# A change to a kernel

A Trainium2 kernel in raw Bass. Each change is traced through the code before it is run; then its result is given, and at the end why.

## The inputs

From the reference program:

~~~python
D_MODEL = 1024
BATCH = 1
SEQ = 256
DEPTH = 2
DEC_BATCH = 8
DEC_SEQ = 4
PAST_LEN = 2048
PAGE_SIZE = 128
N_A_LAYERS = (DEPTH + 1) // 2
N_B_LAYERS = DEPTH // 2
N_VRES = max(N_B_LAYERS - 1, 0)
CHUNK = 128
A_WIDTH = 2 * D_MODEL
A_GROUPS = 8
A_GROUP_DIM = A_WIDTH // A_GROUPS
HEAD_DIM = 64
N_HEADS = D_MODEL // HEAD_DIM
LORA_W = 64
LORA_A = 64
LORA_V = 32
LORA_G = 160
D_FF = 2816
N_EXPERTS = 8
TOP_K = 2
RMS_EPS = 1e-6
LN_EPS = 1e-5
GN_EPS = 64e-5
kernel_name = "gmlp_chunk_rwkv7_hybrid_step"
~~~

The reference program's inputs, by name, type and shape:

~~~text
x_prompt: float32 [1, 256, 1024]
x_sample: float32 [8, 4, 1024]
state_shift: float32 [1, 8, 1024]
state_wkv: float32 [1, 8, 16, 64, 64]
norm_mix_g: float32 [2, 1024]
norm_ffn_g: float32 [2, 1024]
norm_out_g: float32 [1024]
a_w_in: float32 [1, 1024, 4096]
a_b_in: float32 [1, 4096]
a_ln_g: float32 [1, 2048]
a_ln_b: float32 [1, 2048]
a_w_s: float32 [1, 8, 128, 128]
a_b_s: float32 [1, 8, 128]
a_w_out: float32 [1, 2048, 1024]
b_mu: float32 [1, 6, 1024]
b_w_rkv: float32 [1, 3, 1024, 1024]
b_w0: float32 [1, 1024]
b_w1: float32 [1, 1024, 64]
b_w2: float32 [1, 64, 1024]
b_a0: float32 [1, 1024]
b_a1: float32 [1, 1024, 64]
b_a2: float32 [1, 64, 1024]
b_v0: float32 [0, 1024]
b_v1: float32 [0, 1024, 32]
b_v2: float32 [0, 32, 1024]
b_g1: float32 [1, 1024, 160]
b_g2: float32 [1, 160, 1024]
b_k_k: float32 [1, 1024]
b_k_a: float32 [1, 1024]
b_r_k: float32 [1, 16, 64]
b_lnx_g: float32 [1, 1024]
b_lnx_b: float32 [1, 1024]
b_w_out: float32 [1, 1024, 1024]
f_w_gate: float32 [1, 1024, 2816]
f_w_up: float32 [1, 1024, 2816]
f_w_down: float32 [1, 2816, 1024]
m_router: float32 [1, 1024, 8]
m_w_gate: float32 [1, 8, 1024, 2816]
m_w_up: float32 [1, 8, 1024, 2816]
m_w_down: float32 [1, 8, 2816, 1024]
~~~

## The kernel

This version passes the check below. Parts that the changes do not touch are left out, as marked.

~~~python
from contextlib import ExitStack
import concourse.bass as bass
from concourse import mybir
ALU = mybir.AluOpType
ACT = mybir.ActivationFunctionType
AX_X = mybir.AxisListType.X
F32 = mybir.dt.float32
F32R = mybir.dt.float32r
I32 = mybir.dt.int32
U32 = mybir.dt.uint32
P = 128
D, DC = 1024, 8
NP_, NB, NS = 256, 8, 4
SMP = NB * NS
T = NP_ + SMP
TILES = ((0, 128), (128, 128), (256, 32))
AW, AC = 2048, 16
G = 8
FF, FC = 2816, 22
H, HD = 16, 64
LW, LG = 64, 160
E_, CAP = 8, 96
# ... lines 23 to 26 left out
SLOT = 2048
RING = 4
MRING = 8
ARENA = 49328
# ... lines 31 to 34 left out
def trunk_kernel(nc, a, out):
    with ExitStack() as ctx:
        def sb(name, shape, dt=F32):
            return ctx.enter_context(nc.sbuf_tensor(name, shape, dt))
        def sem(name):
            return ctx.enter_context(nc.semaphore(name))
        banks = [ctx.enter_context(nc.psum_tensor(f"bank{i}", [P, 512], F32)) for i in range(8)]
# ... lines 42 to 46 left out
        ones = sb("ones", [P, P])
# ... lines 48 to 51 left out
        with nc.sbuf_tensor("arena", [P, ARENA], F32) as arena:
            pass
        with ExitStack() as ff:
            def sbf(name, shape, dt=F32R):
                return ff.enter_context(nc.sbuf_tensor(name, shape, dt))
# ... lines 57 to 63 left out
        with ExitStack() as first:
            def sba(name, shape, dt=F32R):
                return first.enter_context(nc.sbuf_tensor(name, shape, dt))
# ... lines 67 to 75 left out
        with ExitStack() as second:
            def sbb(name, shape, dt=F32R):
                return second.enter_context(nc.sbuf_tensor(name, shape, dt))
# ... lines 79 to 84 left out
        with ExitStack() as third:
            third.enter_context(nc.sbuf_tensor("skip_f", [P, 19712], F32))
            vP = third.enter_context(nc.sbuf_tensor("vP", [P, AC, T], F32))
        with ExitStack() as fourth:
            def sbd(name, shape, dt=F32R):
                return fourth.enter_context(nc.sbuf_tensor(name, shape, dt))
            sbd("skip_h", [P, RING * SLOT + 2 * DC * T], F32)
            xvL, xkL, xkH = [sbd(name, [P, DC, T]) for name in ("xvL", "xkL", "xkH")]
# ... lines 93 to 98 stand in the diff
        hH, hL = [sb(name, [P, FC, CAP], F32R) for name in ("hH", "hL")]
        with nc.sbuf_tensor("ytk", [P, 3, 2, D], F32) as ytk:
            pass
        rows2 = sb("xrow", [P, 2, D])
        xrow = rows2[0:CAP]
        xgH, xgL = [sb(name, [P, DC, 2 * CAP], F32R) for name in ("xgH", "xgL")]
        ytk_rest = sb("ytk_rest", [P, 4 * D - 4 * DC * CAP])
        emem = sb("emem", [P, 1024])
        xtk = sb("xtk", [P, 3, D])
        yS = sb("yS", [P, D])
        sgE = sb("sgE", [P, 512])[0:CAP]
# ... lines 110 to 115 stand in the diff
            v = (arena if mem is None else mem)[0:parts, off:off + n]
            return v.rearrange(pattern, **kw) if pattern else v
        def tokens(off, chunks=DC):
            return view(off, chunks * T, "p (c t) -> p c t", c=chunks)
        def slot(i, pattern, parts=P, n=SLOT, off=0, **kw):
            return view(i * SLOT + off, n, pattern, parts=parts, **kw)
        B = [RING * SLOT + DC * T * k for k in range(10)]
        TOK = B[9] + DC * T
# ... lines 124 to 172 left out
        XT = view(B[0], 2 * D, "p (i h t) -> p i h t", i=2, h=H)
        X = view(B[0] + 2048, D, "p (h t) -> p h t", h=H)
# ... lines 175 to 199 left out
        W1q = view(CHN + 4096, 512, parts=2 * SMP)
        Qs = view(CHN + 4608, 256, "p (q r t) -> p q r t", q=4, r=2)
        XTq, Xq, T1q = [view(B[0] + 4352 + 512 * k, 512, "p (h t) -> p h t", parts=2 * SMP, h=H) for k in range(3)]
        SB = slice(SMP, 2 * SMP)
        wkvo = view(CHN + 1024 + 4 * T, 512, "p (c j) -> p c j", c=DC)
        def eview(off, n, pattern=None, parts=P, **kw):
            return view(off, n, pattern, parts=parts, mem=emem, **kw)
        tri = eview(0, P)
        slots_i = eview(128, CAP)
        exp_i = eview(224, E_)
        rbase = 256
# ... lines 211 to 218 stand in the diff
        pk = eview(rbase + 308, 6, "p (i k) -> p i k", i=3)
        pk1, pk2, pk3 = [eview(rbase + 316 + 8 * k, 6, "p (i k) -> p i k", i=3) for k in range(3)]
        ci = eview(rbase + 340, 6, "p (i k) -> p i k", i=3).bitcast(I32)
        ixi = eview(rbase + 348, E_).bitcast(I32)
# ... lines 223 to 232 stand in the diff
        psel = eview(rbase + 368, 48, "p (i k e) -> p i k e", i=3, k=2)
        S = {}
        for name in """const pool_order vec_in x_in wsS_in vec_ready tr_ready xt_ready sq_ready
            norm_sum rms_ready rinv_ready h_ready f_hi f_lo f_xh f_xl bias_lo sq_sum gr_ready ws_tr ws_copied ws_masked z_ready gelu_done
# ... lines 237 to 242 left out
            gn_root gn_add g_ready yg_ready wo_ready r_const edge_rows r_logit r_chain r_exp r_sel r_pos r_most x0_rows x0_high
# ... lines 244 to 284 left out
        piece([(lambda s: slot(s, None, n=D), a["b_g2"][0, 0:P]),
               (lambda s: slot(s, None, parts=LG - P, n=D, off=D), a["b_g2"][0, P:LG])], "g_ready", DC)
        w = a["b_w_out"][0].rearrange("(k p) n -> p k n", p=P)
        for q in range(4):
            piece([(lambda s: slot(s, "p (k n) -> p k n", k=DC), w[:, :, 256 * q:256 * q + 256])],
                  "wo_ready", 2 * q + 2)
        sums, arrival = [0] * RING, []
        for n, (loads, _, _) in enumerate(pieces):
            sums[n % RING] += 16 * len(loads)
            arrival.append(sums[n % RING])
# ... lines 295 to 300 stand in the diff
            return ("ffu_ready" if n % 2 else "ffg_ready", n - n % 2 + 2) if n < 22 else ("fd_ready", n - 21)
        def norm_pe(k, sq):
            nc.tensor.wait_ge(S["sq_sum"], (DC - 2) * k)
            nc.tensor.matmul(banks[6][:, 0:T], ones[:, :], sq[:, 0, :], start=True, stop=False)
            nc.tensor.wait_ge(S["sq_ready"], DC * k)
            nc.tensor.matmul(banks[6][:, 0:T], ones[:, :], sq[:, DC - 1, :], start=False, stop=True) \
                .then_inc(S["norm_sum"], 1)
        def norm_add(k, sq):
            for c in range(1, DC - 1):
                nc.gpsimd.wait_ge(S["sq_ready"], DC * (k - 1) + c + 1)
                if c > 1:
                    nc.gpsimd.wait_ge(S["sq_sum"], (DC - 2) * (k - 1) + c - 1)
                nc.gpsimd.tensor_tensor(sq[:, 0, :], sq[:, 0, :], sq[:, c, :], ALU.add).then_inc(S["sq_sum"], 1)
# ... lines 314 to 320 left out
        def norm_act(k, sq):
# ... lines 322 to 327 left out
            nc.scalar.activation(rinv[:, :], rt[:, :], ACT.Exp, scale=-0.5).then_inc(S["rinv_ready"], 1)
        def norm_dve(k, gain, dst):
            nc.vector.wait_ge(S["rinv_ready"], k)
# ... lines 331 to 396 left out
        def eslot(g):
            return (g + RING) % MRING
        def hslot(g):
            return (g + 2) % HRING
        def expert_load(sp, rd, g):
            e, i = g // EPIECES, g % EPIECES
            if i < 20:
                w = a["m_w_up" if i % 4 >= 2 else "m_w_gate"][0, e].rearrange("(k p) n -> p k n", p=P)
                src = w[:, 4 * (i % 2):4 * (i % 2) + 4, 512 * (i // 4):512 * (i // 4) + 512]
                dst = ering[:, eslot(g), :].rearrange("p (k n) -> p k n", k=4)
            elif i < 22:
                w = a["m_w_up" if i == 21 else "m_w_gate"][0, e].rearrange("(k p) n -> p k n", p=P)
                src = w[:, :, 2560:FF]
                dst = ering[:, eslot(g), :].rearrange("p (k n) -> p k n", k=DC)
            else:
                src = a["m_w_down"][0].rearrange("e (r k p) n -> (e r) p k n", k=2, p=P)[e * 11 + (i - 22)]
                dst = ering[:, eslot(g), :].rearrange("p (k n) -> p k n", k=2)
# ... lines 414 to 424 left out
        ROWS_AT = (5, 6, 7, 0, 1, 3)
        FIRST_AT = (2, 6, 7, 5)
        def main(rd):
            return isinstance(rd, int)
        def hrows(h2):
            return slice(64 * h2, 64 * h2 + 64)
        def bc(ap, axis, shape):
            return ap.unsqueeze(axis).to_broadcast(shape)
        def vec_rows(eng, lo, hi):
            at = 0
            for name, n in VEC_ROWS:
                src = a[name]
# ... lines 437 to 446 left out
        def _(sp):
# ... lines 448 to 475 left out
            for p in range(DC):
                rows = a["state_wkv"][0, :, 2 * p:2 * p + 2].rearrange("(q x) h i j -> x i q h j", x=2)
# ... lines 478 to 480 left out
            for st in steps:
# ... lines 482 to 487 left out
                if st[0] == "q_st":
                    p = st[1]
                    q_wait(sp, "q_so", p)
                    rows = out["wkv_sample"][0, :, 2 * p:2 * p + 2].rearrange("(q x) h i j -> x i q h j", x=2)
# ... lines 492 to 503 left out
            def e_round(rd):
                for g in range(ALL):
                    if g > EPIECES and g % EPIECES == 12:
                        y_store(rd, g // EPIECES - 1)
                    if main(rd) and g == RING:
                        sp.wait_ge(S["wo_ready"], DC)
                    if main(rd) and g == 18:
                        rows_store()
                    expert_load(sp, rd, g)
                if not main(rd):
                    y_store(rd, E_ - 1)
# ... lines 515 to 518 left out
            def store(i):
                n = TILES[i][1]
                dst = out["y_sample"].rearrange("b t d -> (b t) d") if i == 2 else out["y_prompt"][0, P * i:P * i + P, :]
# ... lines 522 to 542 left out
        def _(pool):
            g = nc.gpsimd
            count = [0]
            def step(ins):
                count[0] += 1
                ins.then_inc(S["pool_order"], 1)
                pool.wait_ge(S["pool_order"], count[0])
# ... lines 550 to 582 left out
            for mk, width, ch in ((mskW, P, CH), (mskS[0:SMP], SMP, NS)):
# ... lines 584 to 588 left out
                for m in range(width // SMP if width == P else 2):
                    step(g.affine_select(out=v4[:, m], in_=v4[:, m], compare_op=ALU.is_ge, fill=0.0,
                                         base=0, pattern=[[-ch, width // ch], [0, ch]], channel_multiplier=1))
# ... lines 592 to 614 left out
            g.tensor_tensor(wa_mu.rearrange("p k (i n) -> p k i n", i=2), wa.rearrange("p k (i n) -> p k i n", i=2),
                            bc(mu_wa, 3, [P, DC, 2, LW]), ALU.mult).then_inc(S["masks"], 1)
# ... lines 617 to 620 left out
            g.tensor_copy(XT, bc(id64, 1, [P, 2 * H, 64]).rearrange("p (i h) t -> p i h t", i=2)).then_inc(S["masks"], 1)
            pool.wait_ge(S["masks"], 3)
            g.tensor_copy(XTq[SB], bc(id64[SB, SMP:2 * SMP], 1, [SMP, H, SMP])).then_inc(S["masks"], 1)
            def key_blocks(p):
                kk = Kk[0:2 * SMP, 2, P * p:P * p + P].rearrange("p (x j) -> p x j", x=2)
                g.tensor_tensor(KBx[:, p % 2], bc(kk, 2, [2 * SMP, 2, NB, HD]),
                                bc(bmask.unsqueeze(1), 3, [2 * SMP, 2, NB, HD]), ALU.mult).then_inc(S["q_pool"], 1)
# ... lines 628 to 630 left out
            for c in range(DC):
                g.tensor_scalar(bonT[:, c, :], bonT[:, c, :], vcol("b_lnx_b", c), None, ALU.add).then_inc(S["gn_add"], 1)
# ... lines 633 to 650 left out
            step(g.affine_select(out=tri, in_=tri, compare_op=ALU.is_gt, fill=0.0, base=0,
                                 pattern=[[1, P]], channel_multiplier=-1))
            g.iota(slots_i, pattern=[[1, CAP]], base=0, channel_multiplier=0,
                   allow_small_or_imprecise_dtypes=True).then_inc(S["r_const"], 1)
            g.iota(exp_i, pattern=[[1, E_]], base=0, channel_multiplier=0,
                   allow_small_or_imprecise_dtypes=True).then_inc(S["r_const"], 1)
            g.memset(chosen, 0.0).then_inc(S["r_const"], 1)
            g.memset(place, 0.0).then_inc(S["r_const"], 1)
            for i in range(3):
                g.iota(tokid[:, i:i + 1], pattern=[[0, 1]], base=P * i, channel_multiplier=1,
# ... lines 661 to 666 stand in the diff
            g.tensor_tensor(router, router, bc(gain3, 2, [P, DC, E_]), ALU.mult).then_inc(S["r_const"], 1)
            step(g.memset(yS[0:1, :], 0.0))
            for e in (LAST, E_):
                pool.dma_start(Dy[CAP * e:CAP * e + 1, :], yS[0:1, :]).then_inc(S["edge_rows"], 16)
            pool.dma_start(outg[:, :], a["norm_out_g"].rearrange("(o n) -> o n", o=1).to_broadcast([P, D])) \
                .then_inc(S["edge_rows"], 16)
            for c in range(DC):
                pool.wait_ge(S["r_chain"], c + 1)
# ... lines 675 to 681 stand in the diff
                for e in range(0 if rd else 1, E_):
                    pool.wait_ge(S["e_it"], rd * E_ + e)
                    if rd or e >= 2:
                        pool.wait_ge(S["e_xtr"], rd * 2 * E_ + 2 * (e - 1))
                    g.indirect_dma_start(out=xrow[:, e % 2, :], out_offset=None, in_=Dh[:, :],
                                         in_offset=bass.IndirectOffsetOnAxis(ap=ixi[0:CAP, e:e + 1], axis=0)) \
                        .then_inc(S["e_rows"], 16)
                pool.wait_ge(S["c_idx"], rd + 1)
                if rd:
                    pool.wait_ge(S["e_yout"], rd * 16 * E_ + 16 * LAST)
                    pool.wait_ge(S["e_piece"], rd * ALL + ALL)
                else:
                    pool.wait_ge(S["e_yout"], 16 * LAST)
                    pool.wait_ge(S["e_xtr"], 2 * E_)
                rows = (E_ if rd else LAST) * CAP + 1
                for i, (_, n) in enumerate(TILES):
                    for k in range(2):
                        dst = ytk[0:n, i, k, :] if rd else got[(2 * i + k) % 3][0:n, :]
                        if not rd and 2 * i + k >= 1:
                            pool.wait_ge(S["c_in"], 16 * (2 * i + k))
                        if not rd and 2 * i + k >= 3:
                            pool.wait_ge(S["c_add"], 2 * i + k - 2)
                        g.indirect_dma_start(out=dst, out_offset=None, in_=Dy[0:rows, :],
                                             in_offset=bass.IndirectOffsetOnAxis(ap=ci[0:n, i, k:k + 1], axis=0)) \
                            .then_inc(S["c_in"], 16)
            e_round(0)
            pool.wait_ge(S["r_most"], 2)
# ... lines 709 to 713 left out
        def _(act):
# ... lines 715 to 730 left out
            def a_w_high(n):
# ... lines 732 to 735 left out
                nc.scalar.activation(inW[n % 3], a_raw(n), ACT.Copy).then_inc(S["f_hi"], 1)
# ... lines 737 to 754 left out
            for g_ in range(32):
                act.wait_ge(S["z_ready"], g_ + 1)
                c = (g_ + 16) % 32
                dst = uT[:, c, :] if c < 16 else vT[:, c - 16, :]
# ... lines 759 to 841 left out
            def decay_rate(n):
                act.wait_ge(S["lo2_ready"], n + 1)
                dst, name = (aT, "b_a0") if n % 2 else (dT, "b_w0")
# ... lines 845 to 849 left out
            for n in range(16):
                act.wait_ge(S["kvr_ready"], n + 1)
                dst = (kT[:, n % 8, :], vfT[:, n % 8, :])[n // 8]
# ... lines 853 to 879 left out
            for n in range(18):
                act.wait_ge(S["tk_tr"], n + 1)
                m, i, q = n // 6, n % 6 // 2, n % 2
                rows = TILES[i][1]
                dst = Kk[SB, 2] if (m, i) == (1, 2) else tok[0:rows, (0, 2, 1)[m], i]
                s_.activation(dst[:, 512 * q:512 * q + 512], banks[4 + n % 2][0:rows, :], ACT.Copy).then_inc(S["tk_act"], 1)
            for st in steps:
                k = st[0]
                if k == "x0":
                    i = st[1]
                    for x in range(2):
                        for f in range(2):
                            act.wait_ge(S["xt_tr"], 2 * i + f + 1)
                            dst = XT[:, i, 8 * f:8 * f + 8, :] if x else X[:, 8 * f:8 * f + 8, :]
# ... lines 894 to 938 left out
                elif k == "q_w1":
                    q_wait(act, "q_w1", st[1])
                    s_.activation(W1q[SB], banks[7][SB, :], ACT.Copy).then_inc(S["q_act"], 1)
                elif k == "q_u":
                    g_ = st[1]
                    q_wait(act, "q_u", g_)
                    s_.activation(Vk[SB, 2, 512 * g_:512 * g_ + 512], banks[7][SB, :], ACT.Copy).then_inc(S["q_act"], 1)
                elif k == "q_st":
                    p = st[1]
                    q_wait(act, "q_st", p)
                    s_.activation(nat[p], banks[6 if p in (0, 1, 2, 4, 6) else 7][:, :].rearrange("p (q h j) -> p q h j", q=NB // 2, h=2),
                                  ACT.Copy).then_inc(S["q_act"], 1)
# ... lines 951 to 961 left out
                elif k == "state":
                    act.wait_ge(S["end_tr"], 3)
                    s_.activation(wkvo, banks[6][:, :].rearrange("p (c j) -> p c j", c=DC), ACT.Copy).then_inc(S["end_rows"], 1)
# ... lines 965 to 970 left out
            def e_w_high(rd, g):
                act.wait_ge(landed[eslot(g)], dense[eslot(g)] + rd * (16 * ALL // MRING) + 16 * (g // MRING + 1))
                if not (main(rd) and g < HRING):
                    act.wait_ge(S["e_piece"], rd * ALL + (g - HRING + 1))
                s_.activation(wH[:, hslot(g), :], ering[:, eslot(g), :], ACT.Copy).then_inc(S["e_hi"], 1)
            def e_x_high(rd, e):
                for j in range(2):
                    act.wait_ge(S["e_xtr"], rd * 2 * E_ + (2 * e + j + 1))
                    s_.activation(xgH[:, 4 * j:4 * j + 4, CAP * (e % 2):CAP * (e % 2) + CAP],
                                  banks[2 + j][:, 0:4 * CAP].rearrange("p (c s) -> p c s", c=4),
                                  ACT.Copy).then_inc(S["e_xga"], 1)
            def e_result(rd, e):
                act.wait_ge(S["e_piece"], rd * ALL + (e + 1) * EPIECES)
                if not main(rd) or e:
                    act.wait_ge(S["e_yout"], rd * 16 * E_ + 16 * e - (0 if main(rd) else 16))
# ... lines 986 to 1008 stand in the diff
                              scale=1.0 / D).then_inc(S["rms_ready"], 1)
# ... lines 1010 to 1023 stand in the diff
                    e_w_high(rd, 0)
                    e_w_high(rd, 1)
                    e_x_high(rd, 0)
                for g in range(ALL):
                    e, i = g // EPIECES, g % EPIECES
                    if i == 0 and e:
                        e_result(rd, e - 1)
                    if i in SILU_AT:
                        q = SILU_AT.index(i)
                        act.wait_ge(S["e_piece"], rd * ALL + g)
                        if not main(rd) or 6 * e + q:
                            act.wait_ge(S["e_he"], rd * 6 * E_ + (6 * e + q))
                        w = 512 if q < 5 else 256
                        s_.activation(sgE[:, 0:w], banks[0][0:CAP, 0:w], ACT.Silu).then_inc(S["e_sg"], 1)
                    if i in HID_AT:
                        q = HID_AT.index(i)
                        nb = 4 if q < 5 else 2
                        act.wait_ge(S["e_htr"], rd * 6 * E_ + (6 * e + q + 1))
                        s_.activation(hH[:, 4 * q:4 * q + nb, :], banks[6 + q % 2][:, 0:nb * CAP]
                                      .rearrange("p (j s) -> p j s", j=nb), ACT.Copy).then_inc(S["e_hh"], 1)
                    if i == 27 and e < E_ - 1:
                        e_x_high(rd, e + 1)
                    if main(rd) and e == LAST and i == 10:
                        act.wait_ge(S["last_sx"], 4)
                        s_.activation(SwT, banks[2][0:CAP, 0:T], ACT.Copy).then_inc(S["last_sx"], 1)
                    if main(rd) and e == LAST and i == 24:
                        s_.activation(w7[:, 2, 0:1], eps[:, 0:1], ACT.Sqrt)
                        act.wait_ge(S["e_yout"], 16 * LAST)
                    if g + 2 < ALL and not (main(rd) and g == 0):
                        e_w_high(rd, g + 2)
                if not main(rd):
                    e_result(rd, E_ - 1)
            e_round(0)
            def last_evict():
                act.wait_ge(S["last_sx"], 6)
                s_.activation(yS[0:CAP, 0:512], banks[4][0:CAP, :], ACT.Copy).then_inc(S["e_ya"], 1)
                act.wait_ge(S["e_piece"], ALL)
                s_.activation(yS[0:CAP, 512:1024], banks[5][0:CAP, :], ACT.Copy).then_inc(S["e_yd"], 1)
# ... lines 1062 to 1073 left out
            with act.Else():
                act.wait_ge(S["last_sx"], 6)
                s_.activation(yS[0:CAP, 0:512], banks[4][0:CAP, :], ACT.Copy).then_inc(S["e_ya"], 1)
# ... lines 1077 to 1099 left out
        def _(dve):
# ... lines 1101 to 1204 left out
                    v.tensor_tensor(vL[:, c - 1, :], vP[:, c - 1, :], vH[:, c - 1, :].bitcast(F32), ALU.subtract).then_inc(S["f_xl"], 1)
# ... lines 1206 to 1365 left out
            for st in steps:
# ... lines 1367 to 1382 left out
                elif k == "xl":
                    _, i, m = st
                    for x in range(0 if m < 5 else 1, 2):
                        for f in range(2):
                            dve.wait_ge(S["x_ready"], x_count(i, m, f, x))
                            dst = XT[:, i, 8 * f:8 * f + 8, :] if x else X[:, 8 * f:8 * f + 8, :]
# ... lines 1389 to 1404 left out
                elif k == "s":
# ... lines 1406 to 1408 left out
                    if c:
                        dve.wait_ge(S["s_scaled"], c)
                        v.tensor_tensor(St[:, (c + 1) % 2], bank, St[:, (c + 1) % 2], ALU.add).then_inc(S["s_done"], 1)
                    else:
                        v.tensor_copy(St[:, 1], bank).then_inc(S["s_done"], 1)
                elif k == "q_score":
                    g_ = st[1]
                    q_wait(dve, "q_score", g_)
                    for h2 in range(2):
                        v.tensor_tensor(MSq[:, 8 * g_ + h2:8 * g_ + 8:2],
                                        banks[6 + h2][0:2 * SMP, 0:256].rearrange("p (q r t) -> p q r t", q=4, r=2),
                                        bc(mskS, 1, [2 * SMP, 4, 2, SMP]), ALU.mult).then_inc(S["q_dve"], 1)
# ... lines 1421 to 1429 left out
                elif k == "q_y":
                    g_ = st[1]
                    q_wait(dve, "q_y", g_)
                    v.tensor_tensor(yT[:, 4 * g_:4 * g_ + 4, NP_:T], banks[7][:, 0:128].rearrange("p (q t) -> p q t", q=4),
                                    Qs[:, :, 1, :], ALU.add).then_inc(S["q_dve"], 1)
                elif k == "gm":
                    c = st[1]
                    dve.wait_ge(S["gn_mean"], c + 1)
                    v.scalar_tensor_tensor(out=yT[:, c, :], in0=banks[2 + c % 2][:, 0:T], scalar=-1.0 / HD, in1=yT[:, c, :],
                                           op0=ALU.mult, op1=ALU.add).then_inc(S["gn_yc"], 1)
# ... lines 1440 to 1442 left out
                elif k == "gate":
# ... lines 1444 to 1447 left out
                    dve.wait_ge(S["g_ready"], c + 1)
                    v.tensor_tensor(yT[:, c, :], banks[c % 4][:, 0:T], yT[:, c, :], ALU.mult).then_inc(S["yg_ready"], 1)
            def e_w_low(rd, g):
# ... lines 1451 to 1461 stand in the diff
                ins.then_inc(S["r_chain"], 1)
            def steps_done():
                dve.wait_ge(S["r_chain"], chain[0])
# ... lines 1465 to 1505 stand in the diff
                elif not main(rd) or e > 2:
                    dve.wait_ge(S["e_ix"], rd * E_ + (e - 2))
                o = CAP * (e % 2)
                for i, (_, n) in enumerate(TILES):
                    v.tensor_scalar(Sx[0:n, i, o:o + CAP], slots_i[0:n, :], place[0:n, i, e:e + 1],
                                    chosen[0:n, i, e:e + 1], ALU.is_equal, ALU.mult).then_inc(S["e_sx"], 1)
# ... lines 1512 to 1520 stand in the diff
                    o = CAP * (e % 2)
                    v.tensor_tensor(xgL[:, 4 * j:4 * j + 4, o:o + CAP],
                                    banks[2 + j][:, 0:4 * CAP].rearrange("p (c s) -> p c s", c=4),
                                    xgH[:, 4 * j:4 * j + 4, o:o + CAP].bitcast(F32), ALU.subtract).then_inc(S["e_xgd"], 1)
# ... lines 1525 to 1531 left out
            def c_index(rd):
                base = 0 if main(rd) else rd * 4 + 1
                trash = (LAST if main(rd) else E_) * CAP
                v.tensor_scalar(pk1, pk, 0.0, None, ALU.is_ge).then_inc(S["c_chain"], 1)
                dve.wait_ge(S["c_chain"], base + 1)
                v.scalar_tensor_tensor(out=pk2, in0=pk, scalar=float(CAP), in1=pk1, op0=ALU.is_lt, op1=ALU.mult) \
                    .then_inc(S["c_chain"], 1)
                v.scalar_tensor_tensor(out=pk3, in0=topf[:, :, 0:2], scalar=float(CAP), in1=pk, op0=ALU.mult,
                                       op1=ALU.add).then_inc(S["c_chain"], 1)
                dve.wait_ge(S["c_chain"], base + 3)
                if main(rd):
                    v.scalar_tensor_tensor(out=pk2, in0=topf[:, :, 0:2], scalar=float(LAST), in1=pk2, op0=ALU.is_lt,
                                           op1=ALU.mult).then_inc(S["c_chain"], 1)
                    dve.wait_ge(S["c_chain"], base + 4)
                v.scalar_tensor_tensor(out=pk1, in0=pk3, scalar=-float(trash), in1=pk2, op0=ALU.add, op1=ALU.mult) \
                    .then_inc(S["c_chain"], 1)
                dve.wait_ge(S["c_chain"], base + (5 if main(rd) else 4))
                v.tensor_scalar(ci, pk1, float(trash), None, ALU.add).then_inc(S["c_idx"], 1)
            def last_slots():
# ... lines 1551 to 1556 left out
                for i, (_, n) in enumerate(TILES):
                    v.tensor_tensor(w7[0:n, 2, i:i + 1], w7[0:n, 0, i:i + 1], w7[0:n, 1, i:i + 1], ALU.add).then_inc(S["o_next"], 1)
# ... lines 1559 to 1562 left out
            def add_got(j):
# ... lines 1564 to 1568 left out
                v.scalar_tensor_tensor(out=xtk[0:n, i, :], in0=got[j % 3][0:n, :], scalar=wts[0:n, i, 3 + k:4 + k],
                                       in1=xtk[0:n, i, :], op0=ALU.mult, op1=ALU.add).then_inc(S["c_add"], 1)
# ... lines 1571 to 1573 left out
            def add_half(hf, i):
                n = TILES[i][1]
                dve.wait_ge(S["last_sx"], (6, 9)[hf] + i + 1)
                v.tensor_tensor(xtk[0:n, i, 512 * hf:512 * hf + 512], banks[(0, 2, 6)[i] + hf][0:n, :],
                                xtk[0:n, i, 512 * hf:512 * hf + 512], ALU.add).then_inc(S["c_add"], 1)
# ... lines 1579 to 1583 left out
            def combine(rd):
                for i, (_, n) in enumerate(TILES):
                    for k in range(2):
# ... lines 1587 to 1589 left out
                        v.scalar_tensor_tensor(out=xtk[0:n, i, :], in0=ytk[0:n, i, k, :], scalar=wts[0:n, i, 3 + k:4 + k],
                                               in1=xtk[0:n, i, :], op0=ALU.mult, op1=ALU.add).then_inc(S["c_add"], 1)
            def weights_chain():
                for i, (_, n) in enumerate(TILES):
                    dve.wait_ge(S["r_exp"], 3)
                    link(v.tensor_scalar(wts[0:n, i, 2:3], wts[0:n, i, 1:2], 1.0, None, ALU.add))
                    link(v.reciprocal(wts[0:n, i, 3:4], wts[0:n, i, 2:3]))
                    link(v.tensor_tensor(wts[0:n, i, 4:5], wts[0:n, i, 1:2], wts[0:n, i, 3:4], ALU.mult))
                    for k in range(2):
                        link(v.scalar_tensor_tensor(out=psel[0:n, i, k, :], in0=exp_i[0:n, :], scalar=topf[0:n, i, k:k + 1],
                                                    in1=place[0:n, i, 0:8], op0=ALU.is_equal, op1=ALU.mult,
                                                    accum_out=pk[0:n, i, k:k + 1]))
            def token_row(i):
                n = TILES[i][1]
                dve.wait_ge(S["h_act"], 6)
# ... lines 1605 to 1617 stand in the diff
                    e_index(rd, 0)
                    e_w_low(rd, 0)
                    e_w_low(rd, 1)
                    e_x_low(rd, 0)
                    c_index(rd)
                for g in range(ALL):
# ... lines 1624 to 1641 left out
                    if i in HID_AT:
# ... lines 1643 to 1645 left out
                        v.tensor_tensor(hL[:, 4 * q:4 * q + nb, :], banks[6 + q % 2][:, 0:nb * CAP]
                                        .rearrange("p (j s) -> p j s", j=nb), hH[:, 4 * q:4 * q + nb, :].bitcast(F32),
                                        ALU.subtract).then_inc(S["e_hl"], 1)
# ... lines 1649 to 1666 left out
            dve.wait_ge(S["edge_rows"], 64)
            with dve.If(dve.value_load(most_i[0:1, 0:1], min_val=0, max_val=T) > CAP):
                add_last(0)
                add_last(1)
                with dve.Fori(0, 2) as ps:
                    dve.wait_ge(S["c_add"], ps * 6 + 12)
                    dve.wait_ge(S["c_in"], ps * 96 + 96)
                    v.tensor_scalar(place, place, float(-CAP), None, ALU.add).then_inc(S["o_next"], 1)
# ... lines 1675 to 1700 left out
        def _(pe):
# ... lines 1702 to 1816 left out
            for n in range(22, FPIECES):
                c, hf = (n - 22) // 2, n % 2
# ... lines 1819 to 1881 left out
            def to_tokens(m):
# ... lines 1883 to 1887 left out
                src = (vfT, BtT, KtT)[m]
                for n in range(6 * m, 6 * m + 6):
# ... lines 1890 to 1892 left out
                    t0, rows = TILES[i]
# ... lines 1894 to 1959 left out
            for st in steps:
# ... lines 1961 to 2251 left out
                elif k == "wo":
# ... lines 2253 to 2259 left out
                    for c in range(4):
                        mm = t.matmul(banks[4 + c][:, 0:T], wo[c // 2][:, k_, P * (c % 2):P * (c % 2) + P], yT[:, k_, :],
                                      start=(k_ == 0), stop=(k_ == DC - 1))
                        if k_ == DC - 1:
                            mm.then_inc(S["wo_ready"], 1)
# ... lines 2265 to 2270 left out
            def row_transposes(n):
                i, q = n % 3, n // 3
                t0, rows = TILES[i]
                pe.wait_ge(S["xt_ready"], 3 * DC + 4 * q + 4)
                for j in range(4):
                    mm = t.transpose(banks[ROWS_AT[n]][0:rows, P * j:P * j + P], xT[:, 4 * q + j, t0:t0 + rows], ident[:, :])
                mm.then_inc(S["h_tr"], 1)
            pe.wait_ge(S["r_const"], 10)
            for q in range(2, 4):
                w = slot(arrived(), "p (k n) -> p k n", k=DC)
                for j in range(2):
# ... lines 2282 to 2285 left out
                    mm.then_inc(S["wo_ready"], 1)
                    if c < DC - 1:
                        row_logits(2 * c - 8)
                        row_logits(2 * c - 7)
                    if c < DC - 1:
# ... lines 2291 to 2297 stand in the diff
                for i, (t0, n) in enumerate(TILES):
# ... lines 2299 to 2320 stand in the diff
                for i, (_, rows) in enumerate(TILES):
# ... lines 2322 to 2338 stand in the diff
                    mm = t.transpose(banks[2 + c // 4][:, CAP * (c % 4):CAP * (c % 4) + CAP],
                                     hS[:, c // 4, P * (c % 4):P * (c % 4) + P] if main(rd) and e == 0 else
                                     xrow[:, e % 2, P * c:P * c + P], ident[0:CAP, 0:CAP])
                    if c % 4 == 3:
                        mm.then_inc(S["e_xtr"], 1)
            def product(dst, lhs, rhs, start, stop):
                for m, (l, r) in enumerate(((0, 0), (0, 1), (1, 0))):
                    mm = t.matmul(dst, lhs[l], rhs[r], start=(start and m == 0), stop=(stop and m == 2),
                                  skip_group_check=True)
# ... lines 2348 to 2378 left out
                down(g, 0, 1)
                return down(g, 1, 1)
            def e_round(rd):
# ... lines 2382 to 2387 stand in the diff
                    if main(rd) and g < 2:
                        pe.wait_ge(S["e_xgd"], g + 1)
                    elif i == 0:
# ... lines 2391 to 2398 left out
                    pe.wait_ge(S["e_lo"], rd * ALL + (g + 1))
# ... lines 2400 to 2425 left out
                    if main(rd) and e == LAST and i == 8:
                        pe.wait_ge(S["last_sx"], 3)
                        for t_, (t0, n) in enumerate(TILES):
                            mm = t.transpose(banks[2][0:CAP, t0:t0 + n], Sx[0:n, t_, 0:CAP], ident[0:n, 0:n])
                        mm.then_inc(S["last_sx"], 1)
# ... lines 2431 to 2438 stand in the diff
OUTS = {"y_prompt": (1, NP_, D), "y_sample": (NB, NS, D), "chunk_v": (1, NB, NS, AW), "shift_prompt": (1, 1, D),
        "wkv_prompt": (1, 1, H, HD, HD), "shift_sample": (1, NB, D), "wkv_sample": (1, NB, H, HD, HD)}
def kernel(**inputs):
# ... lines 2442 to 2456 left out
~~~

## The check

Each version is built for the chip and then run in the instruction-level simulator with its race detector on. The run must end, and the outputs must be finite and agree with the reference within bounds. A version can fail by a data race, a semaphore race, a deadlock, NaN or inf, wrong values, a read of memory that it has not written, or a refusal by the build. The simulator fills memory that was never written with NaN and refuses most reads of bytes that still belong to an earlier tile.

## Change 1, to the kernel above

~~~diff
--- before.py
+++ after.py
@@ -93,6 +93,15 @@
             sbd("skip_i", [P, 5 * DC * T], F32)
             kvW = [sbd(f"kvW{i}", [P, SLOT]) for i in range(3)]
             xvH = sbd("xvH", [P, DC, T])
+        with ExitStack() as fifth:
+            def sbe(name, shape, dt=F32R):
+                return fifth.enter_context(nc.sbuf_tensor(name, shape, dt))
+            sbe("skip_j", [P, 28672], F32)
+            xrH, xrL = sbe("xrH", [P, 2, D]), sbe("xrL", [P, 2, D])
+            sbe("skip_k", [P, 2176], F32)
+            xsH = sbe("xsH", [P, D])[0:SMP]
+            sbe("skip_l", [P, 7168], F32)
+            xsL = sbe("xsL", [P, D])[0:SMP]
         ering = sb("ering", [P, MRING, SLOT])
         wH = sb("wH", [P, HRING, SLOT], F32R)
         wL = sb("wL", [P, HRING, SLOT], F32R)
@@ -110,6 +119,7 @@
         outg = sb("outg", [P, D])
         hS = sb("hS", [P, 2, 512])[0:CAP]
         Sx = sb("Sx", [P, 3, 2 * CAP])
+        Sx0 = sb("Sx0", [P, 3, CAP], F32R)
         Dh = nc.dram_tensor("token_rows", (T, D), F32, kind="Internal").ap()
         Dy = nc.dram_tensor("expert_rows", (E_ * CAP + 1, D), F32, kind="Internal").ap()
         def view(off, n, pattern=None, parts=P, mem=None, **kw):
@@ -211,8 +221,8 @@
         def rt3(k, dt=F32):
             v_ = eview(rbase + 32 * k, 27, "p (i e) -> p i e", i=3)
             return v_ if dt is F32 else v_.bitcast(dt)
-        logit, top, topi, topf = rt3(0), rt3(1), rt3(2, U32), rt3(3)
-        oh1, gate, chosen, place, wts = rt3(4), rt3(5), rt3(6), rt3(7), rt3(8)
+        top, topi, topf = rt3(1), rt3(2, U32), rt3(3)
+        oh1, oh2, chosen, place, wts = rt3(4), rt3(5), rt3(6), rt3(7), rt3(8)
         most = eview(rbase + 300, 2)
         most_i = eview(rbase + 302, 1).bitcast(I32)
         tokid = eview(rbase + 304, 3)
@@ -223,10 +233,11 @@
         ost = eview(rbase + 356, 9, "p (k i) -> p k i", k=3)
         w7 = eview(rbase + 476, 9, "p (k i) -> p k i", k=3)
         ost2 = eview(rbase + 486, 3)
-        lnT, rinvT, first_w = eview(760, 3), eview(764, 3), eview(768, 3)
+        lnT, rinvT, slot_w = eview(760, 3), eview(764, 3), eview(768, 1, parts=CAP)
+        sq3 = tokens(36096)
         gainB = rows2[:, 0, :]
         hrow = (yS[:, :], rows2[:, 1, :], ytk_rest[:, :])
-        r_first = DC + 3 * 5 + 3 + 3 * 5
+        r_first = DC + 3 * 2 + 3 + 1 + 1 + 3 * 5
         SwT = view(CHN + 6848, T, parts=CAP)
         got = (rows2[:, 0, :], rows2[:, 1, :], ytk_rest)
         LAST = E_ - 1
@@ -295,6 +306,7 @@
         dense = sums + [16, 16, 16, 0]
         F_GU, FPIECES = 24, 38
         KV, KV_HI, KV_XH, KV_XL = 65, 78, 46, 54
+        ROW_XH, ROW_XL = KV_XH + 2 * DC, KV_XL + 2 * DC
         def f_words(n):
             return SLOT if n < 22 else 11 * P
         def f_used(n):
@@ -661,6 +673,8 @@
                        allow_small_or_imprecise_dtypes=True).then_inc(S["r_const"], 1)
             g.memset(pk, 0.0).then_inc(S["r_const"], 1)
             g.memset(topf, 0.0).then_inc(S["r_const"], 1)
+            g.memset(top, 0.0).then_inc(S["r_const"], 1)
+            g.memset(topi.bitcast(F32), 0.0).then_inc(S["r_const"], 1)
             pool.wait_ge(S["rows_in"], 64)
             pool.wait_ge(S["vec_ready"], 2)
             gain3 = vec[:, col["norm_ffn_g"] + 8:col["norm_ffn_g"] + 16]
@@ -675,7 +689,12 @@
                 g.tensor_tensor(yT[:, c, :], yT[:, c, :], bonT[:, c, :], ALU.add).then_inc(S["gn_add"], 1)
             q_wait(pool, "q_so", DC - 1)
             pool.dma_start(gainB, a["norm_ffn_g"][1:2, :].to_broadcast([P, D])).then_inc(S["edge_rows"], 16)
-            norm_add(3, tokens(B[9]))
+            norm_add(3, sq3)
+            pool.wait_ge(S["wo_ready"], DC)
+            pool.wait_ge(S["e_hi"], 2)
+            pool.wait_ge(S["e_lo"], 1)
+            g.tensor_tensor(wL[:, hslot(1), :], ering[:, eslot(1), :], wH[:, hslot(1), :].bitcast(F32),
+                            ALU.subtract).then_inc(S["e_lo"], 1)
             pool.wait_ge(S["edge_rows"], 64)
             pool.wait_ge(S["hrow_out"], 48)
             def e_round(rd):
@@ -986,23 +1005,36 @@
                 else:
                     act.wait_ge(S["hrow_out"], 48)
                 s_.activation(yS[0:CAP, 0:512], banks[4][0:CAP, :], ACT.Copy).then_inc(S["e_ya"], 1)
-            def row_evict(n):
+            def row_high(n):
                 act.wait_ge(S["h_tr"], n + 1)
+                i, q = n % 3, n // 3
+                dst = xsH[:, :] if i == 2 else xrH[:, i, :]
+                s_.activation(dst[:, 512 * q:512 * q + 512], banks[ROWS_AT[n]][0:TILES[i][1], :], ACT.Copy) \
+                    .then_inc(S["f_xh"], 1)
+            def row_copy(n):
                 i, q = n % 3, n // 3
                 rows = TILES[i][1]
                 s_.activation(xtk[0:rows, i, 512 * q:512 * q + 512], banks[ROWS_AT[n]][0:rows, :], ACT.Copy) \
                     .then_inc(S["h_act"], 1)
-            sq3 = tokens(B[9])
             for c in range(4):
                 norm_square(3, sq3, c)
             e_w_high(0, 0)
             norm_square(3, sq3, 4)
             e_w_high(0, 1)
             norm_square(3, sq3, 5)
-            row_evict(0)
+            row_high(0)
+            row_copy(0)
+            e_w_high(0, 2)
             norm_square(3, sq3, 6)
-            row_evict(1)
+            row_high(1)
+            row_copy(1)
+            row_high(2)
+            row_copy(2)
             norm_square(3, sq3, 7)
+            for n in range(3, 6):
+                row_high(n)
+            for n in range(3, 6):
+                row_copy(n)
             act.wait_ge(S["norm_sum"], 3)
             for rows, lo, hi in ((P, 0, 2), (SMP, 2, 3)):
                 s_.activation(lnT[0:rows, lo:hi], banks[2][0:rows, lo:hi], ACT.Ln, bias=eps[0:rows, 0:1],
@@ -1010,14 +1042,11 @@
             act.wait_ge(S["rms_ready"], 4)
             for rows, lo, hi in ((P, 0, 2), (SMP, 2, 3)):
                 s_.activation(rinvT[0:rows, lo:hi], lnT[0:rows, lo:hi], ACT.Exp, scale=-0.5).then_inc(S["rinv_ready"], 1)
-            for n in range(2, 6):
-                row_evict(n)
-            act.wait_ge(S["r_sel"], 6)
+            act.wait_ge(S["r_sel"], 2)
             act.wait_ge(S["rinv_ready"], 4)
             for i, (_, n) in enumerate(TILES):
                 s_.activation(wts[0:n, i, 1:2], wts[0:n, i, 0:1], ACT.Exp, scale=rinvT[0:n, i:i + 1]).then_inc(S["r_exp"], 1)
             s_.preload_act_table_set("silu_and_others")
-            e_w_high(0, 2)
             e_x_high(0, 0)
             def e_round(rd):
                 if not main(rd):
@@ -1451,11 +1480,23 @@
                 dve.wait_ge(S["e_hi"], rd * ALL + (g + 1))
                 v.tensor_tensor(wL[:, hslot(g), :], ering[:, eslot(g), :], wH[:, hslot(g), :].bitcast(F32),
                                 ALU.subtract).then_inc(S["e_lo"], 1)
+            def row_low(n):
+                dve.wait_ge(S["f_xh"], ROW_XH + n + 1)
+                i, q = n % 3, n // 3
+                src, dst = (xsH[:, :], xsL[:, :]) if i == 2 else (xrH[:, i, :], xrL[:, i, :])
+                v.tensor_tensor(dst[:, 512 * q:512 * q + 512], banks[ROWS_AT[n]][0:TILES[i][1], :],
+                                src[:, 512 * q:512 * q + 512].bitcast(F32), ALU.subtract).then_inc(S["f_xl"], 1)
             for c in range(DC):
                 if c == 6:
                     e_w_low(0, 0)
                 dve.wait_ge(S["wo_ready"], c + 1)
                 v.tensor_tensor(xT[:, c, :], banks[(c + 4) % 8][:, 0:T], xT[:, c, :], ALU.add).then_inc(S["xt_ready"], 1)
+                if c == 5:
+                    row_low(0)
+                if c == 6:
+                    dve.wait_ge(S["edge_rows"], 64)
+                    row_low(1)
+                    row_low(2)
             chain = [DC]
             def step(ins):
                 chain[0] += 1
@@ -1465,41 +1506,29 @@
             def link(ins):
                 step(ins)
                 steps_done()
-            dve.wait_ge(S["r_const"], 10)
+            dve.wait_ge(S["r_const"], 12)
             dve.wait_ge(S["r_logit"], 1)
             for i, (_, n) in enumerate(TILES):
-                step(v.tensor_copy(logit[0:n, i, 0:8], banks[4][0:n, 8 * i:8 * i + 8]))
+                step(v.max(out=top[0:n, i, 0:8], in_=banks[4][0:n, 8 * i:8 * i + 8]))
             steps_done()
             for i, (_, n) in enumerate(TILES):
-                step(v.max(out=top[0:n, i, 0:8], in_=logit[0:n, i, 0:8]))
+                step(v.max_index(out=topi[0:n, i, 0:8], in_max=top[0:n, i, 0:8], in_values=banks[4][0:n, 8 * i:8 * i + 8]))
             steps_done()
+            link(v.tensor_copy(topf[:, :, 0:2], topi[:, :, 0:2]))
+            for k, dst in ((0, oh1), (1, oh2)):
+                step(v.tensor_tensor(dst[:, :, 0:8], bc(exp_i, 1, [P, 3, E_]), topf[:, :, k:k + 1].to_broadcast([P, 3, E_]),
+                                     ALU.is_equal))
+            steps_done()
+            v.tensor_tensor(chosen[:, :, 0:8], oh1[:, :, 0:8], oh2[:, :, 0:8], ALU.add).then_inc(S["r_sel"], 1)
+            v.tensor_tensor(wts[:, :, 0:1], top[:, :, 1:2], top[:, :, 0:1], ALU.subtract).then_inc(S["r_sel"], 1)
+            row_low(3)
+            row_low(4)
+            dve.wait_ge(S["r_pos"], 1)
+            link(v.tensor_copy(place[:, :, 0:8], banks[4][:, 32:56].rearrange("p (i e) -> p i e", i=3)))
             for i, (_, n) in enumerate(TILES):
-                step(v.max_index(out=topi[0:n, i, 0:8], in_max=top[0:n, i, 0:8], in_values=logit[0:n, i, 0:8]))
-            steps_done()
-            for i, (_, n) in enumerate(TILES):
-                step(v.tensor_copy(topf[0:n, i, 0:2], topi[0:n, i, 0:2]))
-            steps_done()
-            for i, (_, n) in enumerate(TILES):
-                step(v.tensor_scalar(oh1[0:n, i, 0:8], exp_i[0:n, :], topf[0:n, i, 0:1], None, ALU.is_equal))
-            steps_done()
-            for i, (_, n) in enumerate(TILES):
-                v.scalar_tensor_tensor(out=chosen[0:n, i, 0:8], in0=exp_i[0:n, :], scalar=topf[0:n, i, 1:2],
-                                       in1=oh1[0:n, i, 0:8], op0=ALU.is_equal, op1=ALU.add).then_inc(S["r_sel"], 1)
-            for i, (_, n) in enumerate(TILES):
-                v.tensor_tensor(wts[0:n, i, 0:1], top[0:n, i, 1:2], top[0:n, i, 0:1], ALU.subtract).then_inc(S["r_sel"], 1)
-            dve.wait_ge(S["rinv_ready"], 4)
-            dve.wait_ge(S["r_sel"], 3)
-            for i, (_, n) in enumerate(TILES):
-                v.tensor_tensor(first_w[0:n, i:i + 1], chosen[0:n, i, 0:1], rinvT[0:n, i:i + 1], ALU.mult).then_inc(S["r_sel"], 1)
-            e_w_low(0, 1)
-            dve.wait_ge(S["r_pos"], 1)
-            for i, (_, n) in enumerate(TILES):
-                step(v.tensor_copy(place[0:n, i, 0:8], banks[4][0:n, 32 + 8 * i:40 + 8 * i]))
-            steps_done()
-            dve.wait_ge(S["r_sel"], 9)
-            for i, (_, n) in enumerate(TILES):
-                v.tensor_scalar(Sx[0:n, i, 0:CAP], slots_i[0:n, :], place[0:n, i, 0:1], first_w[0:n, i:i + 1],
+                v.tensor_scalar(Sx0[0:n, i, :], slots_i[0:n, :], place[0:n, i, 0:1], chosen[0:n, i, 0:1],
                                 ALU.is_equal, ALU.mult).then_inc(S["e_sx"], 1)
+            row_low(5)
             def e_slots(rd, e):
                 if main(rd) and e == 2:
                     dve.wait_ge(S["e_xtr"], 2)
@@ -1512,9 +1541,6 @@
             def e_index(rd, e):
                 dve.wait_ge(S["e_ix"], rd * E_ + e)
                 v.tensor_copy(ixi[0:CAP, e:e + 1], banks[3][0:CAP, 500:501]).then_inc(S["e_it"], 1)
-            v.reduce_max(most[:, 0:1], banks[4][:, 64:72], AX_X).then_inc(S["r_most"], 1)
-            dve.wait_ge(S["r_most"], 1)
-            v.tensor_copy(most_i, most[:, 0:1]).then_inc(S["r_most"], 1)
             def e_x_low(rd, e):
                 for j in range(2):
                     dve.wait_ge(S["e_xga"], rd * 2 * E_ + (2 * e + j + 1))
@@ -1605,13 +1631,20 @@
                 dve.wait_ge(S["edge_rows"], 64)
                 v.scalar_tensor_tensor(out=hrow[i][0:n, :], in0=xtk[0:n, i, :], scalar=rinvT[0:n, i:i + 1],
                                        in1=gainB[0:n, :], op0=ALU.mult, op1=ALU.mult).then_inc(S["h_dve"], 1)
-            e_w_low(0, 2)
+            dve.wait_ge(S["r_pos"], 2)
+            link(v.tensor_copy(slot_w, banks[2][0:CAP, 16:17]))
             for hf in range(2):
                 dve.wait_ge(S["x0_rows"], hf + 1)
-                dve.wait_ge(S["edge_rows"], 64)
-                v.tensor_tensor(hS[:, hf, :], banks[6 + hf][0:CAP, :],
-                                gainB[0:CAP, 512 * hf:512 * hf + 512], ALU.mult).then_inc(S["x0_high"], 1)
+                v.scalar_tensor_tensor(out=hS[:, hf, :], in0=banks[6 + hf][0:CAP, :], scalar=slot_w,
+                                       in1=gainB[0:CAP, 512 * hf:512 * hf + 512], op0=ALU.mult, op1=ALU.mult) \
+                    .then_inc(S["x0_high"], 1)
             e_x_low(0, 0)
+            dve.wait_ge(S["r_pos"], 3)
+            v.reduce_max(most[:, 0:1], banks[5][:, 64:72], AX_X).then_inc(S["r_most"], 1)
+            dve.wait_ge(S["r_most"], 1)
+            v.tensor_copy(most_i, most[:, 0:1]).then_inc(S["r_most"], 1)
+            dve.wait_ge(S["e_lo"], 2)
+            e_w_low(0, 2)
             def e_round(rd):
                 if not main(rd):
                     e_slots(rd, 0)
@@ -2291,7 +2324,18 @@
                         row_transposes(c - 4)
             row_logits(DC - 2)
             row_logits(DC - 1).then_inc(S["r_logit"], 1)
-            sq3 = tokens(B[9])
+            for n in range(3, 6):
+                row_transposes(n)
+            pe.wait_ge(S["r_sel"], 1)
+            first = True
+            for i, (_, n) in enumerate(TILES):
+                for j in range(i + 1):
+                    nj = TILES[j][1]
+                    lhs = tri[0:n, 0:n] if j == i else ones[0:nj, 0:n]
+                    mm = t.matmul(banks[4][0:n, 32 + 8 * i:40 + 8 * i], lhs, chosen[0:nj, j, 0:8],
+                                  start=first, stop=(j == i), skip_group_check=True)
+                    first = False
+            mm.then_inc(S["r_pos"], 1)
             pe.wait_ge(S["sq_sum"], 3 * (DC - 2))
             pe.wait_ge(S["sq_ready"], 3 * DC)
             for c in (0, DC - 1):
@@ -2299,22 +2343,6 @@
                     mm = t.matmul(banks[2][0:n, i:i + 1], sq3[:, c, t0:t0 + n], ones[:, 0:1],
                                   start=(c == 0 and i == 0), stop=(c > 0), skip_group_check=True)
             mm.then_inc(S["norm_sum"], 1)
-            row_transposes(3)
-            row_transposes(4)
-            pe.wait_ge(S["r_sel"], 3)
-            first = True
-            for i, (_, n) in enumerate(TILES):
-                for j in range(i + 1):
-                    nj = TILES[j][1]
-                    lhs = tri[0:n, 0:n] if j == i else ones[0:nj, 0:n]
-                    t.matmul(banks[4][0:n, 32 + 8 * i:40 + 8 * i], lhs, chosen[0:nj, j, 0:8],
-                             start=first, stop=(j == i), skip_group_check=True)
-                    first = False
-            for j in range(3):
-                nj = TILES[j][1]
-                mm = t.matmul(banks[4][:, 64:72], ones[0:nj, :], chosen[0:nj, j, 0:8], start=False, stop=(j == 2),
-                              skip_group_check=True)
-            mm.then_inc(S["r_pos"], 1)
             def e_index(rd, e):
                 pe.wait_ge(S["e_sx"], rd * 3 * E_ + 3 * (e + 1))
                 o = CAP * (e % 2)
@@ -2322,17 +2350,29 @@
                     mm = t.matmul(banks[3][0:CAP, 500:501], Sx[0:rows, i, o:o + CAP], tokid[0:rows, i:i + 1],
                                   start=(i == 0), stop=(i == 2))
                 mm.then_inc(S["e_ix"], 1)
-            row_transposes(5)
-            pe.wait_ge(S["e_sx"], 3)
+            pe.wait_ge(S["h_act"], 3)
+            pe.wait_ge(S["f_xl"], ROW_XL + 3)
             for hf in range(2):
-                pe.wait_ge(S["h_act"], 3 * hf + 3)
                 for i, (_, n) in enumerate(TILES):
-                    mm = t.matmul(banks[6 + hf][0:CAP, :], Sx[0:n, i, 0:CAP], xtk[0:n, i, 512 * hf:512 * hf + 512],
-                                  start=(i == 0), stop=(i == 2))
+                    if hf == 0:
+                        pe.wait_ge(S["e_sx"], i + 1)
+                    for name, base, src in (("f_xh", ROW_XH, (xrH, xsH)), ("f_xl", ROW_XL, (xrL, xsL))):
+                        pe.wait_ge(S[name], base + 3 * hf + i + 1)
+                        rows = src[1][:, :] if i == 2 else src[0][:, i, :]
+                        mm = t.matmul(banks[6 + hf][0:CAP, :], Sx0[0:n, i, :], rows[:, 512 * hf:512 * hf + 512],
+                                      start=(i == 0 and name == "f_xh"), stop=(i == 2 and name == "f_xl"))
                 mm.then_inc(S["x0_rows"], 1)
+                if hf == 0:
+                    pe.wait_ge(S["rinv_ready"], 4)
+                    for i, (_, n) in enumerate(TILES):
+                        mm = t.matmul(banks[2][0:CAP, 16:17], Sx0[0:n, i, :].bitcast(F32), rinvT[0:n, i:i + 1],
+                                      start=(i == 0), stop=(i == 2))
+                    mm.then_inc(S["r_pos"], 1)
             def e_tokens(rd, e):
                 if not main(rd) or e:
                     pe.wait_ge(S["e_rows"], rd * 16 * E_ + 16 * e)
+                else:
+                    pe.wait_ge(S["h_act"], 6)
                 for c in range(DC):
                     if main(rd) and e == 0 and c % 4 == 0:
                         pe.wait_ge(S["x0_high"], c // 4 + 1)
@@ -2382,6 +2422,11 @@
                 if not main(rd):
                     e_index(rd, 0)
                 e_tokens(rd, 0)
+                if main(rd):
+                    for j in range(3):
+                        nj = TILES[j][1]
+                        mm = t.matmul(banks[5][:, 64:72], ones[0:nj, :], chosen[0:nj, j, 0:8], start=(j == 0), stop=(j == 2))
+                    mm.then_inc(S["r_pos"], 1)
                 for g in range(ALL):
                     e, i = g // EPIECES, g % EPIECES
                     o = CAP * (e % 2)
@@ -2431,8 +2476,8 @@
                 if main(rd):
                     pe.wait_ge(S["e_yd"], E_)
                     last_combine(1)
+            e_round(0)
             pe.wait_ge(S["r_most"], 2)
-            e_round(0)
             with pe.If(pe.value_load(most_i[0:1, 0:1], min_val=0, max_val=T) > CAP):
                 with pe.Fori(0, 2) as ps:
                     e_round(ps + 1)
~~~

### Trace

1. The hunks in order.
 - Arena views: xrH/xrL at word 28672, xsH at 34944, xsL at 43136, ending at 44160.
 - New `Sx0` (F32R, 288 words).
 - `logit`, `gate`, `first_w` go; `oh2`, `slot_w` come; `sq3` moves to 36096; `r_first` is recounted.
 - `ROW_XH`, `ROW_XL` counts are added.
 - Pool: two more `r_const` memsets, and expert piece 1's low part is moved to Pool (`e_lo`).
 - ACT: `row_high` beside `row_copy`, `e_w_high(0, 2)` earlier, `r_sel` 2.
 - DVE: `row_low`; routing reads bank 4 directly; `Sx0`; `most` moves after `e_x_low`.
 - PE: transposes 3 to 5 come first, `r_pos` becomes three counts, x0 uses hi/lo rows, `most` goes to bank 5, and the `r_most` wait goes after `e_round(0)`.

2. Bytes. The arena closes at once, so later `sb` tensors lie over it. If HRING is 3 (its line is left out), wH is 16384..22528 and wL ends at 28672, the figure in `sbe("skip_j", [P, 28672], F32)`. Then hH is 28672..30784, hL ends at 32896, rows2 at 34944, xgH at 36480, xgL at 38016, ytk_rest at 39040, emem at 40064, xtk at 43136, and yS at 44160. So xrH/xrL lie on hH/hL, xsH on xgH, xsL on yS, and sq3 (36096..38400) on xgH, xgL and ytk_rest. All are inside 49328.

3. Can those overlays clash? xsL on yS: Pool zeroes yS and DMAs from it under `edge_rows`. Those two, outg and gainB make 64, and DVE has `dve.wait_ge(S["edge_rows"], 64)` before `row_low(2)`. `token_row` later writes yS, after DVE waited `x0_rows` 2, hence after PE read xsL. `e_x_high` writes xgH after `e_xtr`, which PE posts after its x0 matmuls and norm reads. hH and hL follow the same PE chain. `Sx0`, at about 47296, is written after `r_pos`; older views over those bytes are among the left-out lines.

4. Row banks, ROWS_AT = (5, 6, 7, 0, 1, 3). Row 0 needs `xt_ready` 24+4, after c=1 released bank 5. Rows 3 to 5 need 24+8, so banks 0, 1, 3 are free. x0 writes banks 6 and 7 after `h_act` 3 and `f_xl` ROW_XL+3, so both readers of rows 1 and 2 are done. `e_tokens` writes bank 3 after `h_act` 6; the hf=1, i=2 trip waited ROW_XL+6. Closed.

5. Bank 4. Max and max_index read the logits from it, followed by `steps_done()`; only then does `chosen` post `r_sel` 1, which PE awaits before its `start=first` matmul. The full-height place copy also reads rows 32 to 127 of columns 48 to 55, which the third tile's matmul skips. The wo product for c=0 wrote `banks[(c+4)%8]` = bank 4 over T=288 columns, so those bytes hold old finite data. In the main round, consumers use `place[0:n`. The max_index reads one PSUM tensor; the Trainium skill, on PSUM, exempts the match-load pair's inputs even from the one-PSUM-input rule.

6. Unused rows: top and topi are zeroed, so full-width topf, oh1, oh2 and wts have written inputs. Rows past 32 of tile 2 get chosen = 2, but PE reads `chosen[0:nj, j, 0:8]`.

7. Bank 2. Column 16 uses start=True beside norm columns 0 to 2; PE waits `rinv_ready` 4 first, after ACT's Ln reads. DVE reads it at `r_pos` 2 and waits for the copy through `link`, before `x0_high` lets the transposes into bank 2.

8. Bank 5 and the moved `r_most` wait. PE writes columns 64 to 71 after `e_tokens`, so row 0 is done. Can the down product (piece 22) overwrite it before DVE reads? DVE waits `r_most` 1 before `e_w_low(0, 2)`, which makes `e_lo` 3, and PE needs `e_lo` g+1 = 23. Closed. PE's value load still follows `pe.wait_ge(S["r_most"], 2)`.

9. `e_lo` has two engines. DVE posts 1; Pool waits `e_lo` 1 and posts 2; DVE waits 2 before posting 3. No count can be met by the wrong increment. Pool reads ering slot 5 after `e_hi` 2, itself after ACT's landed wait. Its `wo_ready` 8 wait covers whatever wo reads under wL. Its operands are SBUF, legal for GpSimd.

10. `e_w_high(0, 2)` now runs after `row_copy(0)`. Landing: g=2 is below RING, so SP loads it before its `wo_ready` wait. What the overlaid words 18432..20480 last held is in left-out lines; those words adjoin slots 0 and 2, which ACT already filled at this stage.

11. Deadlock. DVE c=5 `row_low(0)` needs `row_high(0)`, after sq 5 and `h_tr` 1; PE gives that at c=4. At c=6, `row_low(1)` and `row_low(2)` need sq 6 and `h_tr` 3, given by PE at c=6. PE then waits `r_sel` 1, which needs the logits and `r_const` 12. ACT's `norm_sum` 3 follows `r_pos` 1, without a cycle. Pool reaches its `e_lo` piece after `norm_add(3, sq3)`, which needs only squares. DVE then waits `e_lo` 2. No loop.

12. Chain count: 8, max 3, index 3, topf 1, one-hots 2, place 1, slot_w 1, then 15 links: `r_first` = 8+6+3+1+1+15 = 34. It agrees.

13. `r_const`: slots, exp, chosen, place, three tokid, pk, topf make 9; router was 10. With top and topi added, router is 12. DVE's wait was raised, but the PE line still says `pe.wait_ge(S["r_const"], 10)`, met by the top memset. Does PE's `row_logits` read router unordered? There is another path. In Pool's stream, router precedes `step(g.memset(yS[0:1, :], 0.0))`, whose completion Pool awaits, and the `gn_add` additions of bonT into yT. Those feed the gate, `yg_ready` and the wo matmuls, which precede the logits. The Trainium skill gives each Q7 core strict FIFO, and an instruction completes only when all eight are done; so a later Pool completion carries router's completion. Every logit therefore follows router in time. What remains is whether the race detector credits that chain rather than the count; the printed lines do not say.

14. Values: Sx0 is 0/1, exact in F32R; hi and lo rows are summed in one bank with start only at i=0 high and stop at i=2 low. The rms factor returns through `slot_w`, zero for an empty slot. This equals the old `first_w` weighting. xtk is still filled by `row_copy`.

15. Weighing: no deadlock, wrong value or illegal operand follows from the printed lines. The riskiest access is PE's read of router behind a count two short; the later Pool work that PE depends on closes it. The forecast is a pass, with a data race there as the main alternative.

Verdict before the run: it passes the check (chance of passing: 66 in 100).

### Result

The version failed with a data race.

~~~text
PsumBankConflict: PSUM bank conflict (core 0): DVE READ(bank5) and the earlier Activation READ(bank5) both use PSUM bank 5, partitions 0-31, and nothing orders them: the earlier instruction is Activation instruction #416 and engine DVE is only synchronized with Activation instructions through #415.
Prior Instruction I-3419 : ACT Activation out=[dt.float32@xtk_set:[[3072, 128], [1, 512]]] in=[dt.float32@bank5_set:[[512, 128], [1, 512]], 0, 1, 0] func=ActivationFunctionType.Copy  update:S[h_act]++1
Current Instruction I-7513 : DVE TensorTensor wait:S[f_xh]>=63 out=[dt.float32r@xrL_set:[[2048, 128], [1, 512]]] in=[dt.float32@bank5_set:[[512, 128], [1, 512]], dt.float32@xrH_set:[[2048, 128], [1, 512]]] op=AluOpType.subtract  update:S[f_xl]++1
~~~

## Trying a fix

The message pairs two reads of bank 5. Activation #416 writes `xtk` and updates `h_act`: it is `row_copy(0)`. The DVE subtract writes `xrL` after `f_xh` 63 = `ROW_XH` 62 + 1: it is `row_low(0)`. Its wait covers only `row_high(0)`, #415, and ACT issues the copy afterwards, so the two reads may overlap. The change set this off by giving each row bank a DVE reader in `row_low` without a wait for `row_copy`. All six rows share the slip. The repair must order each copy before its subtract. A wait for `h_act` n + 1 inside `row_low` serves every call, since copies run in order of n. The change also left PE's `r_const` wait at 10, although `router` now posts 12; that stale count is raised too.

~~~diff
--- before.py
+++ after.py
@@ -1483,4 +1483,5 @@
             def row_low(n):
                 dve.wait_ge(S["f_xh"], ROW_XH + n + 1)
+                dve.wait_ge(S["h_act"], n + 1)
                 i, q = n % 3, n // 3
                 src, dst = (xsH[:, :], xsL[:, :]) if i == 2 else (xrH[:, i, :], xrL[:, i, :])
@@ -2309,5 +2310,5 @@
                     mm = t.transpose(banks[ROWS_AT[n]][0:rows, P * j:P * j + P], xT[:, 4 * q + j, t0:t0 + rows], ident[:, :])
                 mm.then_inc(S["h_tr"], 1)
-            pe.wait_ge(S["r_const"], 10)
+            pe.wait_ge(S["r_const"], 12)
             for q in range(2, 4):
                 w = slot(arrived(), "p (k n) -> p k n", k=DC)
~~~

Each `row_low(n)` now follows both ACT reads of its bank. No cycle appears: `row_copy` waits for nothing from DVE beyond what `row_high` and the squares need, and copies 3 to 5 precede ACT's `r_sel` wait. Pool posts all twelve `r_const` counts without needing PE's logits. The remaining risk is a second fault hidden by the first, likely in an overlay over left-out lines, such as `Sx0` or `wH` slot 18432. Chance of passing: 77 in 100.

The patched version passed the check.

The run confirms that the patched order passes; it was not run on a chip. The wait on `h_act` cures the fault, since each `row_low` now follows its copy; `row_low(3)` thereby also waits behind `row_high(4)` and `row_high(5)`. The try said that the repair must order the copy before the subtract, but either order separates the two reads: a `row_copy` that waits for the `f_xl` count of its `row_low` would do so too. Placing each `row_copy` before its `row_high`, with the `h_tr` wait moved ahead of the copy, would let `f_xh` cover both reads. The latter alternative was not run. The raised `r_const` count was not tested alone, so its need is unproven.

## Why change 1 failed

Two engines may not access one PSUM bank and quadrant at the same time, reads against reads included; the rule comes from the message and from the Trainium skill's PSUM page. Before the change `row_evict` alone read the row transposes, so one ACT reader needed no partner. A chip would be harmed if the reads overlap: the page measured this pairing raising `PSUM_COLLISION`, with mostly wrong data.

The trace in hindsight. Step 4 went wrong. It asked only whether a later writer could reach a row bank before "both readers of rows 1 and 2 are done", and ended "Closed." It never paired the two readers with each other, though `row_high(0)` is directly followed by `row_copy(0)` in the printed code.

Step 5 holds: the full-height place copy does read old bank data in the third tile's rows 32 to 127, and the patched version keeps that copy. Step 15 took the read behind `pe.wait_ge(S["r_const"], 10)`, which step 13 had examined, for the riskiest access, and forecast a pass. The message names a row bank instead, so that weighing and forecast were wrong. The patched version raises that count to 12, so its pass does not show whether the chain of step 13 would have sufficed. Step 10 left the earlier contents of the wH words that `e_w_high(0, 2)` fills to unseen lines; the patched version keeps that early call and passes.

To carry over. When a change adds a second engine's access to a PSUM bank, pair every access on one engine, read or write, with every access on the other that touches the same bank and the same 32-partition quadrant, and find what orders them; a count posted by the first of two same-engine reads does not cover the second.
